# A change to a kernel

A Trainium2 kernel in raw Bass for eight cores. Each change is traced through the code before it is run; then its result is given, and at the end why.

## The inputs

From the reference program:

~~~python
D_MODEL = 1024
BATCH = 8
SEQ = 2048
DEPTH = 4
DEC_BATCH = 128
DEC_SEQ = 1
PAST_LEN = 16384
W_A = D_MODEL
W_B = D_MODEL
W_C = 2 * D_MODEL
POOL_WINDOWS = (2, 4, 8, 16)
POOL_GROUPS = 4
POOL_GW = W_A // POOL_GROUPS
POOL_CTX = 15
SGU_GROUPS = 4
SGU_GW = W_B // SGU_GROUPS
CHUNK = 128
CONV_WIDTH = 3
CONV_CTX = CONV_WIDTH - 1
N_MEM = 256
XA_HEADS = 4
XA_HD = D_MODEL // XA_HEADS
EPS = 1e-6
def setup_inputs(seed: int = 0) -> dict:
    key = jax.random.key(seed)
    ks = jax.random.split(key, 26)
    n_even = (DEPTH + 1) // 2
    n_odd = DEPTH // 2
    def nrm(k, shape, scale=1.0):
        return jax.random.normal(k, shape, jnp.float32) * scale
    return {
        "x_prompt": nrm(ks[0], (BATCH, SEQ, D_MODEL)),
        "x_sample": nrm(ks[1], (DEC_BATCH, DEC_SEQ, D_MODEL)),
        "mem_prompt": nrm(ks[2], (BATCH, N_MEM, D_MODEL)),
        "state_pool": nrm(ks[3], (n_even, DEC_BATCH, POOL_CTX, W_A)),
        "state_conv": nrm(ks[4], (n_odd, DEC_BATCH, CONV_CTX, W_C)),
        "cache_mem_k": nrm(ks[5], (DEPTH, DEC_BATCH, N_MEM, XA_HEADS, XA_HD)),
        "cache_mem_v": nrm(ks[6], (DEPTH, DEC_BATCH, N_MEM, XA_HEADS, XA_HD)),
        "norm_mix_g": 1.0 + nrm(ks[7], (DEPTH, D_MODEL), 0.05),
        "norm_xattn_g": 1.0 + nrm(ks[8], (DEPTH, D_MODEL), 0.05),
        "norm_mem_g": 1.0 + nrm(ks[9], (DEPTH, D_MODEL), 0.05),
        "w_in_ab": nrm(ks[10], (n_even, D_MODEL, 2 * W_A + 3 * W_B), D_MODEL ** -0.5),
        "pool_maps": nrm(ks[11], (n_even, POOL_GROUPS, POOL_GW, POOL_GW), POOL_GW ** -0.5),
        "pool_scale": 0.5 + nrm(ks[12], (n_even, W_A), 0.05),
        "sgu_w": nrm(ks[13], (n_even, SGU_GROUPS, CHUNK, CHUNK), CHUNK ** -0.5),
        "sgu_b": 1.0 + nrm(ks[14], (n_even, SGU_GROUPS, CHUNK), 0.1),
        "sgu_g": 1.0 + nrm(ks[15], (n_even, W_B), 0.05),
        "w_out_ab": nrm(ks[16], (n_even, W_A + W_B, D_MODEL), (W_A + W_B) ** -0.5),
        "w_in_c": nrm(ks[17], (n_odd, D_MODEL, 4 * W_C), D_MODEL ** -0.5),
        "conv_w": nrm(ks[18], (n_odd, CONV_WIDTH, W_C), CONV_WIDTH ** -0.5),
        "w_out_c": nrm(ks[19], (n_odd, W_C, D_MODEL), W_C ** -0.5),
        "w_q": nrm(ks[20], (DEPTH, D_MODEL, D_MODEL), D_MODEL ** -0.5),
        "w_k": nrm(ks[21], (DEPTH, D_MODEL, D_MODEL), D_MODEL ** -0.5),
        "w_v": nrm(ks[22], (DEPTH, D_MODEL, D_MODEL), D_MODEL ** -0.5),
        "w_o": nrm(ks[23], (DEPTH, D_MODEL, D_MODEL), D_MODEL ** -0.5),
        "norm_final_g": 1.0 + nrm(ks[24], (D_MODEL,), 0.05),
    }
~~~

## The kernel

This version passes the check below. Parts that the changes do not touch are left out, as marked.

~~~python
from contextlib import ExitStack
import numpy as np
import concourse.bass as bass
import concourse.mybir as mybir
from concourse.bass_utils import run_bass_kernel_spmd
F32 = mybir.dt.float32
BF16 = mybir.dt.bfloat16
I32 = mybir.dt.int32
AF = mybir.ActivationFunctionType
ALU = mybir.AluOpType
AX = mybir.AxisListType
NCORES = 8
D = 1024
SEQ = 2048
NS = 16
NT = SEQ + NS
DEPTH = 4
EPS = 1e-6
BLK = [(0, 512), (512, 512), (1024, 512), (1536, 256), (1792, 256 + NS)]
LEN = [512, 512, 512, 256, 256]
MIX = [0, 4, 1, 2, 3]
POOL_W = (2, 4, 8, 16)
NW = 8
NC = 4
HALO = 16
class Tally:
    def __init__(self):
        self.value = {}
        self.table = {}
        self.bank = {}
        self.sem = None
    def begin(self, sem):
        self.value = {}
        self.sem = sem
    def sig(self, name, *key):
        self.value[name] = self.value.get(name, 0) + 1
        self.table[key] = (name, self.value[name])
        return (self.sem[name] if self.sem else None), 1
    def dma(self, name, *key):
        self.value[name] = self.value.get(name, 0) + 16
        self.table[key] = (name, self.value[name])
        return (self.sem[name] if self.sem else None), 16
    def note(self, name, *key):
        self.table[key] = (name, self.value.get(name, 0))
    def at(self, *key):
        if self.sem is None:
            return None, 0
        name, value = self.table[key]
        return self.sem[name], value
class Waiter:
    def __init__(self, eng):
        self.eng = eng
        self.seen = {}
    def wait_ge(self, sem, value):
        if sem is None or self.seen.get(id(sem), 0) >= value:
            return
        self.seen[id(sem)] = value
        self.eng.wait_ge(sem, value)
class Dry:
    def then_inc(self, sem, n):
        return self
    def wait_ge(self, sem, value):
        return self
    def op(self, *args, **kw):
        return self
    matmul = transpose = activation = dma_start = memset = affine_select = iota = op
    tensor_copy = tensor_tensor = tensor_scalar = scalar_tensor_tensor = tensor_reduce = reciprocal = op
def build_program():
    nc = bass.Bass("TRN2", target_bir_lowering=False)
    def din(name, shape):
        return nc.dram_tensor(name, list(shape), F32, kind="ExternalInput").ap()
    def dout(name, shape):
        return nc.dram_tensor(name, list(shape), F32, kind="ExternalOutput").ap()
# ... lines 74 to 88 left out
    mn_d = nc.dram_tensor("mn", [DEPTH, 128, 2048], BF16, kind="Internal").ap()
    with ExitStack() as st:
        def sb(name, shape, dt):
            return st.enter_context(nc.sbuf_tensor(name, list(shape), dt))
        XP = sb("XP", [128, 8, NT], F32)
        H = sb("H", [128, 8, NT], BF16)
        YA = sb("YA", [128, 8, NT], BF16)
        WB = sb("WB", [128, NW, 2048], BF16)
        SCR = sb("SCR", [128, 4096], F32)
        SQ = sb("SQ", [128, 2, 1024], BF16)
        KV = sb("KV", [128, 4096], BF16)
        PADS = sb("PADS", [128, 4096], BF16)
        RS = sb("RS", [128, 2, 512], F32)
        GV = sb("GV", [128, 216], F32)
        onesb = sb("onesb", [128, 128], BF16)
        ident = sb("ident", [128, 128], BF16)
        INVT = sb("INVT", [128, 4, 16], F32)
        EO = sb("EO", [128, 800], F32)
        SE = sb("SE", [128, 256], F32)
        SPB = sb("SPB", [128, 256], BF16)
        VST = sb("VST", [128, 2], F32)
        NM = sb("NM", [128, 2, 4], F32)
        SM = sb("SM", [128, 2, 4], F32)
        RC = sb("RC", [128, 2, 4], F32)
        SN = sb("SN", [128, 3], F32)
        HD = sb("HD", [128, 2, 16], F32)
        PS2 = sb("PS2", [128, 2, NS], F32)
        WSC = sb("WSC", [16, 4], F32)
        EPSC = sb("EPSC", [128, 1], F32)
        PSA = st.enter_context(nc.psum_tensor("PSA", [128, 8, 512], F32))
        EOb = EO[:].bitcast(BF16)
        WT = EOb[:, 0:512].rearrange("p (g t) -> p g t", g=4)
        DG = EOb[0:16, 512:576].rearrange("p (g t) -> p g t", g=4)
        XO = EO[:, 288:544].rearrange("p (c x) -> p c x", c=8)
        CSUM = EO[:, 544:672].rearrange("p (c s) -> p c s", c=8)
        SCX = EO[:, 0:512].rearrange("p (c r s) -> p c r s", c=16, r=2)
        CO = EO[:, 512:800].rearrange("p (c x) -> p c x", c=16)
        SCb = SCR[:].bitcast(BF16)
        VN = SCb[:, 0:2048].rearrange("p (a c) -> p a c", a=2)
        JK = SCb[:, 2048:3072].rearrange("p (a c) -> p a c", a=2)
        GVT = SCR[:, 1536:2560]
        BS8 = SCR[:, 2560:3584].rearrange("p (c t) -> p c t", c=8)
        WTS = SCR[:, 3584:4096].rearrange("p (g t) -> p g t", g=4)
        SG = SCb[:, 0:2048].rearrange("p (a c) -> p a c", a=4)
        XA = SCR[:, 0:2112].rearrange("p (a j c) -> p a j c", a=2, j=2)
        PT1 = SCR[:, 2112:2640]
        PT2 = SCR[:, 2640:3168]
        POOLED = SQ[:].rearrange("p a (j c) -> p a j c", j=2)
        CG = SCR[:, 0:1024].rearrange("p (a c) -> p a c", a=2)
        CX = SCR[:, 1024:2052].rearrange("p (a c) -> p a c", a=2)
        CV = SCR[:, 2052:3076].rearrange("p (a c) -> p a c", a=2)
        KT = KV[:, 0:2048].rearrange("p (d m) -> p d m", d=8)
        VM = KV[:, 2048:4096].rearrange("p (a c) -> p a c", a=2)
        SPOOL = KV[:].bitcast(F32)[:, 0:1920].rearrange("p (c s r) -> p c s r", c=8, s=NS)
        QPAD = PADS[:, 0:2048].rearrange("p (c x) -> p c x", c=8)
        PPAD = PADS[:, 2048:4096].rearrange("p (c x) -> p c x", c=8)
        MNT = PADS[:, 2048:4096].rearrange("p (k m) -> p k m", k=8)
        MEM = PADS[:].bitcast(F32).rearrange("p (k m) -> p k m", k=8)
        MNS = SQ[:].rearrange("p a c -> p (a c)").rearrange("p (k m) -> p k m", k=8)
        NSV = SQ[:].rearrange("p a c -> p (a c)").bitcast(F32)[0:16, :]
        YAf = YA[:].rearrange("p a b -> p (a b)")
        QT = YAf[:, 0:4096].rearrange("p (d c) -> p d c", d=8)
        PT = YAf[:, 4096:8192].rearrange("p (d c) -> p d c", d=8)
        PTOK = YAf[:, 8192:12288].rearrange("p (t c) -> p t c", t=4)
        E32 = YAf[:, 12288:16384].bitcast(F32).rearrange("p (a c) -> p a c", a=2)
        def gcol(c):
            return GV[:, c:c + 1]
        def cols(b):
            t0, n = BLK[b]
            return slice(t0, t0 + n)
        def bankb(b):
            return PSA[:, b, :].bitcast(BF16)
        def cache_unit(k):
            return SCb[:, (k % NC) * 2048:(k % NC) * 2048 + 2048]
        def tiles(b):
            return [(BLK[b][0] + k * 128) // 128 for k in range(LEN[b] // 128)]
        def block_of(ti):
            return ti // 4 if ti < 12 else (3 if ti < 14 else 4)
        def stage_before(n):
            if n % 2:
                return ("ya out" if (n // 2) % 2 == 0 else "c1 out"), n // 2
            return "o out", n // 2 - 1
        def gain_base(n):
            return 112 if n == 2 * DEPTH else (32 if n % 2 else 0) + (n // 2) * 8
        FIRST = {1: (1, 0), 2: (1, 1), 4: (2, 0), 5: (2, 1), 7: (3, 0), 8: (3, 1), 10: (4, 0), 11: (4, 1),
                 13: ("mem", 0), 14: ("mem", 1)}
        T = Tally()
        T.rs = {}
        def pe_program(pe):
# ... lines 178 to 180 left out
            nw = [0]
            pend = []
            count = [0]
            def open_bank(b):
                if b in free:
                    q.wait_ge(*T.at(*free[b]))
            def next_bank(*key):
                b = ring[0]
                ring[0] = (b + 1) % 6
                T.bank[key] = b
                open_bank(b)
                return b
            def next_pair(*key):
                b = ring[0] + ring[0] % 2
                b = 0 if b == 6 else b
                ring[0] = (b + 2) % 6
                T.bank[key] = b
                open_bank(b)
                open_bank(b + 1)
                return b
            def weights(nk=8, ncol=256):
                n = nw[0]
                nw[0] += 1
                return n, WB[:, n % NW, 0:nk * ncol].rearrange("p (a b) -> p a b", a=nk)
            def loaded(w):
                q.wait_ge(*T.at("weights", w[0]))
                return w[1]
            def release(w):
                T.note("pe_done", "weights read", w[0])
            def norm_pair(n, b, p):
                width = 256 if n == "mem" else BLK[b][1]
                q.wait_ge(*T.at("square", n, b, p))
                if p == 0:
                    open_bank(7)
                for c in range(2):
                    mm = pe.matmul(PSA[:, 7, 0:width], lhsT=onesb[:], rhs=SQ[:, p % 2, c * width:(c + 1) * width],
                                   start=(p == 0 and c == 0), stop=(p == 3 and c == 1))
                mm.then_inc(*T.sig("pe_done", "norm sum", n, b, p))
                free[7] = ("norm ln", n, b)
            def step():
                count[0] += 1
                while pend and pend[0][0] + 3 <= count[0]:
                    norm_pair(*pend.pop(0)[1])
            def flush():
                while pend:
                    norm_pair(*pend.pop(0)[1])
            def group(key, w, c0, src, b, by, nk=8):
                n = BLK[b][1]
                wv = loaded(w)
                k = next_bank(*key)
                for kc in range(nk):
                    mm = pe.matmul(PSA[:, k, 0:n], lhsT=wv[:, kc, c0:c0 + 128], rhs=src[:, kc], start=(kc == 0), stop=(kc == nk - 1))
                mm.then_inc(*T.sig("pe_done", *key))
                free[k] = by
                step()
            def h_block(b):
                return H[:, :, cols(b)]
            def ya_block(b):
                return YA[:, :, cols(b)]
            def out_proj(tag, i, ready):
                for pr in range(4):
                    w = weights()
                    for jj in range(2):
                        fc = pr * 2 + jj
                        for b in range(5):
                            q.wait_ge(*T.at(*ready(b)))
                            group((tag, i, fc, b), w, jj * 128, ya_block(b), b, ("res", tag, i, fc, b))
                    release(w)
            def out_feature(tag, i, n, w, src, fc, b):
                group((tag, i, fc, b), w[fc // 2], (fc % 2) * 128, src, b, ("res", tag, i, fc, b))
                if fc % 2:
                    pend.append((count[0], (n, b, fc // 2)))
            def out_proj_blocks(tag, i, n, ready):
                w = [weights() for _ in range(4)]
                for b in MIX:
                    q.wait_ge(*T.at(*ready(b)))
                    for fc in range(8):
                        out_feature(tag, i, n, w, ya_block(b), fc, b)
                for u in w:
                    release(u)
            def mem_kv(i, pr):
                q.wait_ge(*T.at("mem norm loaded", i))
                w = weights()
                wv = loaded(w)
                k = next_bank("kv", i, 0, pr)
                for jj in range(2):
                    for kc in range(8):
                        mm = pe.matmul(PSA[:, k, jj * 256:(jj + 1) * 256], lhsT=wv[:, kc, jj * 128:(jj + 1) * 128], rhs=MNT[:, kc, :],
                                       start=(kc == 0), stop=(kc == 7))
                mm.then_inc(*T.sig("pe_done", "kv", i, 0, pr))
                free[k] = ("kv out", i, 0, pr)
                release(w)
                w = weights()
                wv = loaded(w)
                k = next_bank("kv", i, 1, pr)
                for mt in range(2):
                    for kc in range(8):
                        mm = pe.matmul(PSA[:, k, mt * 256:(mt + 1) * 256], lhsT=MNT[:, kc, mt * 128:(mt + 1) * 128], rhs=wv[:, kc, :],
                                       start=(kc == 0), stop=(kc == 7))
                mm.then_inc(*T.sig("pe_done", "kv", i, 1, pr))
                free[k] = ("kv out", i, 1, pr)
                release(w)
            def v_proj(i, ti, w):
                t0, m = ti * 128, (128 if ti < 16 else NS)
                q.wait_ge(*T.at("h", 2 * i, block_of(ti)))
                k = next_pair("v", i, ti)
                for qd in range(4):
                    wv = loaded(w[qd])
                    for kc in range(8):
                        mm = pe.matmul(PSA[0:m, k + qd // 2, (qd % 2) * 256:(qd % 2) * 256 + 256], lhsT=H[:, kc, t0:t0 + m],
                                       rhs=wv[:, kc, :], start=(kc == 0), stop=(kc == 7))
                mm.then_inc(*T.sig("pe_done", "v", i, ti))
                free[k] = free[k + 1] = ("v normed", i, ti)
# ... lines 294 to 307 left out
            def even_layer(i):
# ... lines 309 to 312 left out
                for ti in range(17):
                    v_proj(i, ti, w)
                    if i == 0 and ti in FIRST:
                        what, half = FIRST[ti]
                        for p in (2 * half, 2 * half + 1):
# ... lines 318 to 321 left out
                for u in w:
                    release(u)
                v_mix(i, 16)
                for pr in range(4):
                    wg, wu = weights(), weights()
                    for jj in range(2):
                        cc = pr * 2 + jj
                        for b in range(5):
                            group(("gb", i, cc, b), wg, jj * 128, h_block(b), b, ("gb silu", i, cc, b))
                            group(("u", i, cc, b), wu, jj * 128, h_block(b), b, ("yb", i, cc, b))
                    release(wg)
                    release(wu)
                out_proj("yb out", i, lambda b: ("yb", i, 7, b))
                def ya_map(g, b, wm):
                    q.wait_ge(*T.at("pooled", i, g, b))
                    for jj in range(2):
                        cc = g * 2 + jj
                        group(("map", i, cc, b), wm, jj * 128, POOLED[:, b % 2, :, 0:BLK[b][1]], b, ("ya", i, cc, b), nk=2)
                for g in range(4):
                    wx, wga, wm = weights(), weights(), weights(2, 256)
                    for b in range(5):
                        for jj in range(2):
                            group(("xa", i, g * 2 + jj, b), wx, jj * 128, h_block(b), b, ("xa copy", i, g * 2 + jj, b))
                        for jj in range(2):
                            group(("ga", i, g * 2 + jj, b), wga, jj * 128, h_block(b), b, ("ga silu", i, g * 2 + jj, b))
                        if b:
                            ya_map(g, b - 1, wm)
                    release(wx)
                    release(wga)
                    mem_kv(i, g)
                    ya_map(g, 4, wm)
                    release(wm)
                out_proj_blocks("ya out", i, 2 * i + 1, lambda b: ("ya", i, 7, b))
            def odd_layer(i):
                for half in range(2):
                    for pr in range(4):
                        w = [weights() for _ in range(4)]
                        for jj in range(2):
                            fc = half * 8 + pr * 2 + jj
                            for b in range(5):
                                q.wait_ge(*T.at("h", 2 * i, b))
                                group(("cg", i, fc, b), w[0], jj * 128, h_block(b), b, ("cg copy", i, fc, b))
                                group(("xc", i, fc, b), w[1], jj * 128, h_block(b), b, ("cx", i, fc, b))
                                group(("bg", i, fc, b), w[2], jj * 128, h_block(b), b, ("bg mult", i, fc, b))
                                group(("g", i, fc, b), w[3], jj * 128, h_block(b), b, ("g silu", i, fc, b))
                        for u in w:
                            release(u)
                        if half:
                            mem_kv(i, pr)
                    if half == 0:
                        out_proj("c0 out", i, lambda b: ("yc", i, 7, b))
                    else:
                        out_proj_blocks("c1 out", i, 2 * i + 1, lambda b: ("yc", i, 15, b))
            def q_proj(i, dc, b, w):
                q.wait_ge(*T.at("h", 2 * i + 1, b))
                group(("q", i, dc, b), w[dc // 2], (dc % 2) * 128, h_block(b), b, ("q copy", i, dc, b))
            def scores(i, ti):
                b = block_of(ti)
                c0 = ti * 128 - BLK[b][0]
                q.wait_ge(*T.at("q copy", i, 7, b))
                q.wait_ge(*T.at("kt", i, 3))
                k = next_pair("scores", i, ti)
                for h in range(4):
                    for dcc in range(2):
                        mm = pe.matmul(PSA[:, k + h // 2, (h % 2) * 256:(h % 2) * 256 + 256], lhsT=QT[:, 2 * h + dcc, c0:c0 + 128],
                                       rhs=KT[:, 2 * h + dcc, :], start=(dcc == 0), stop=(dcc == 1))
                mm.then_inc(*T.sig("pe_done", "scores", i, ti))
                free[k] = free[k + 1] = ("exp", i, ti)
            def p_transpose(i, ti):
                b = block_of(ti)
                tl = ti - BLK[b][0] // 128
                q.wait_ge(*T.at("p act", i, ti))
                q.wait_ge(*T.at("p dve", i, ti))
                k = next_bank("p transpose", i, ti)
                for j in range(8):
                    mm = pe.transpose(out=bankb(k)[:, j * 128:(j + 1) * 128], in_=PTOK[:, tl, j * 128:(j + 1) * 128], identity=ident[:])
                mm.then_inc(*T.sig("pe_done", "p transpose", i, ti))
                free[k] = ("pt", i, ti)
            def pv(i, dc, b):
                q.wait_ge(*T.at("pt", i, tiles(b)[-1]))
                q.wait_ge(*T.at("vm", i, 3))
                k = next_bank("pv", i, dc, b)
                for mt in range(2):
                    mm = pe.matmul(PSA[:, k, 0:LEN[b]], lhsT=VM[:, mt, dc * 128:(dc + 1) * 128], rhs=PT[:, 2 * (dc // 2) + mt, 0:LEN[b]],
                                   start=(mt == 0), stop=(mt == 1))
                mm.then_inc(*T.sig("pe_done", "pv", i, dc, b))
                free[k] = ("o", i, dc, b)
            def cache(i, k):
# ... lines 410 to 416 left out
                for c in range(2):
                    for h in range(4):
                        if k < NS:
                            mm = pe.matmul(PSA[32 * h:32 * h + 16, 6, 0:256], lhsT=QPAD[:, 2 * h + c, s * 16:(s + 1) * 16],
                                           rhs=cu[:, (2 * h + c) * 256:(2 * h + c + 1) * 256],
                                           start=(s == 0 and c == 0), stop=(s == NS - 1 and c == 1))
                        else:
                            mm = pe.matmul(PSA[32 * h:32 * h + 16, 6, 256:512], lhsT=PPAD[:, 2 * h + c, s * 16:(s + 1) * 16],
                                           rhs=cu[:, c * 1024 + h * 256:c * 1024 + (h + 1) * 256],
                                           start=(s == 0 and c == 0), stop=(s == NS - 1 and c == 1))
                mm.then_inc(*T.sig("pe_done", "cache read", i, k))
                free[6] = ("so", i)
            def sample_transpose(i, what):
                q.wait_ge(*T.at(what, i))
                k = next_bank(what + " transpose", i)
                for c in range(2):
                    mm = pe.transpose(out=bankb(k)[:, c * 128:(c + 1) * 128], in_=SPB[:, c * 128:(c + 1) * 128], identity=ident[:])
                mm.then_inc(*T.sig("pe_done", what + " transpose", i))
                free[k] = (("p pad", i) if what == "sp" else ("so back", i))
            def attention(i):
# ... lines 437 to 454 left out
                for b in range(4):
                    for dc in range(8):
                        if b < 3:
                            q_proj(i, dc, b + 1, wq)
                        if dc < len(tiles(b)):
                            p_transpose(i, tiles(b)[dc])
                        if b < 3 and dc % 2:
                            cache(i, k)
                            k += 1
                    if b == 2:
                        for u in wq:
                            release(u)
                    if b == 3:
                        flush()
# ... lines 469 to 477 left out
                    for fc in range(8):
                        if b < 3 and fc % 2 == 0 and fc // 2 < len(tiles(b + 1)):
                            scores(i, tiles(b + 1)[fc // 2])
                        if fc == 0:
                            q.wait_ge(*T.at("o", i, 6, b))
                            q.wait_ge(*T.at("o", i, 7, b))
                        out_feature("o out", i, n, wo, h_block(b), fc, b)
                        if (b in (0, 2) and fc % 2) or (b == 3 and fc < 6):
                            cache(i, k)
                            k += 1
                        if b == 1 and fc == 5:
                            sample_transpose(i, "sp")
                sample_transpose(i, "so")
# ... lines 491 to 493 left out
                for u in wo:
                    release(u)
            q.wait_ge(*T.at("constants"))
            for i in range(DEPTH):
# ... lines 498 to 503 left out
        def act_program(act):
            q = Waiter(act)
            sq_free = {}
            rs_free = {}
            nrs = [0]
            def evict(out, key, src, func, done, scale=1.0):
                q.wait_ge(*T.at(*key))
                act.activation(out=out, in_=src, func=func, scale=scale).then_inc(*T.sig("act_done", *done))
            def square(n, b, p):
                if n == "mem":
                    width, src = 256, MEM[:, 2 * p:2 * p + 2, :]
                    q.wait_ge(*T.at("mem loaded"))
                else:
                    width, src = BLK[b][1], XP[:, 2 * p:2 * p + 2, cols(b)]
                    if n:
                        tag, i = stage_before(n)
                        q.wait_ge(*T.at("res", tag, i, 2 * p + 1, b))
                    else:
                        q.wait_ge(*T.at("x loaded", b))
                if p % 2 in sq_free:
                    q.wait_ge(*T.at(*sq_free[p % 2]))
                act.activation(out=SQ[:, p % 2, 0:2 * width].rearrange("p (a c) -> p a c", a=2), in_=src, func=AF.Square).then_inc(
                    *T.sig("act_done", "square", n, b, p))
                sq_free[p % 2] = ("norm sum", n, b, p)
            def norm_rs(n, b):
                width = 256 if n == "mem" else BLK[b][1]
                r = nrs[0] % 2
                nrs[0] += 1
                T.rs[n, b] = r
                q.wait_ge(*T.at("norm sum", n, b, 3))
                if r in rs_free:
                    q.wait_ge(*T.at(*rs_free[r]))
                act.activation(out=RS[:, r, 0:width], in_=PSA[:, 7, 0:width], func=AF.Ln, bias=EPSC[:, 0:1], scale=1.0 / D).then_inc(
# ... lines 537 to 541 left out
            def out_proj_norms(n):
                for j, b in enumerate(MIX):
                    square(n, b, 0)
                    square(n, b, 1)
                    square(n, b, 2)
                    square(n, b, 3)
                    if j < 4:
                        norm_rs(n, b)
            def mem_kv(i, pr):
                for which in range(2):
                    k = T.bank.get(("kv", i, which, pr), 0)
                    if pr:
                        q.wait_ge(*T.at("kv stored", i, which, pr - 1))
                        q.wait_ge(*T.at("vm" if which else "kt", i, pr - 1))
                    elif i == 0:
                        q.wait_ge(*T.at("mem norm", DEPTH - 1))
                    evict(RS[:, which, :], ("kv", i, which, pr), PSA[:, k, :], AF.Copy, ("kv out", i, which, pr))
                    rs_free[which] = ("kv stored", i, which, pr)
            def even_layer(i):
# ... lines 561 to 566 left out
                for ti in range(17):
# ... lines 568 to 581 left out
                    act.activation(out=vst, in_=vst, func=AF.Exp, scale=-0.5).then_inc(*T.sig("act_done", "v rs", i, ti))
                    if i and ti == 0:
                        norm_rs(2 * i, 4)
                    if i == 0 and ti in FIRST:
                        what, half = FIRST[ti]
                        n, b = ("mem", 0) if what == "mem" else (0, what)
# ... lines 588 to 623 left out
            def odd_layer(i):
                cw0 = 120 + (i // 2) * 48
                for fc in range(16):
                    for b in range(5):
                        n, e = BLK[b][1], fc * 5 + b
                        k = T.bank.get(("cg", i, fc, b), 0)
                        if e >= 2:
                            q.wait_ge(*T.at("cx", i, (e - 2) // 5, (e - 2) % 5))
                        evict(CG[:, e % 2, 0:n], ("cg", i, fc, b), PSA[:, k, 0:n], AF.Copy, ("cg copy", i, fc, b))
                        if e == 0:
                            norm_rs(2 * i, 4)
                        if e >= 2:
                            q.wait_ge(*T.at("yc", i, (e - 2) // 5, (e - 2) % 5))
                        q.wait_ge(*T.at("conv halo", i, fc, b))
                        evict(CV[:, e % 2, 0:LEN[b]], ("cx", i, fc, b), CX[:, e % 2, 0:LEN[b]], AF.Copy, ("conv 0", i, fc, b),
                              scale=gcol(cw0 + fc))
                        k = T.bank.get(("g", i, fc, b), 0)
                        evict(YA[:, fc % 8, cols(b)], ("g", i, fc, b), PSA[:, k, 0:n], AF.Silu, ("g silu", i, fc, b))
                    if fc >= 8 and fc % 2:
                        mem_kv(i, (fc - 8) // 2)
                out_proj_norms(2 * i + 1)
            def q_copy(i, dc, b):
                k = T.bank.get(("q", i, dc, b), 0)
                n = BLK[b][1]
                evict(QT[:, dc, 0:n], ("q", i, dc, b), PSA[:, k, 0:n], AF.Copy, ("q copy", i, dc, b), scale=0.0625)
            def exp(i, ti):
                par, tl = ti % 2, ti - BLK[block_of(ti)][0] // 128
                k = T.bank.get(("scores", i, ti), 0)
                q.wait_ge(*T.at("max", i, ti))
                for h in range(4):
                    act.activation(out=E32[:, par, h * 256:(h + 1) * 256], in_=PSA[:, k + h // 2, (h % 2) * 256:(h % 2) * 256 + 256],
                                   func=AF.Exp, bias=NM[:, par, h:h + 1], accum_out=SM[:, par, h:h + 1]).then_inc(
                        *T.sig("act_done", "exp", i, ti))
            def p_norm(i, ti):
                par, tl = ti % 2, ti - BLK[block_of(ti)][0] // 128
                q.wait_ge(*T.at("sum inverse", i, ti))
                for h in (2, 3):
                    act.activation(out=PTOK[:, tl, h * 256:(h + 1) * 256], in_=E32[:, par, h * 256:(h + 1) * 256], func=AF.Copy,
                                   scale=RC[:, par, h:h + 1]).then_inc(*T.sig("act_done", "p act", i, ti))
            def o_copy(i, dc, b):
                k = T.bank.get(("pv", i, dc, b), 0)
                t0 = BLK[b][0]
                evict(H[:, dc, t0:t0 + LEN[b]], ("pv", i, dc, b), PSA[:, k, 0:LEN[b]], AF.Copy, ("o", i, dc, b))
            def attention(i):
# ... lines 668 to 682 left out
                for b in range(4):
                    if b < 3:
                        for dc in range(8):
                            q_copy(i, dc, b + 1)
                            if dc == 2 and b:
                                norm_rs(n, b - 1)
                    else:
# ... lines 690 to 692 left out
                    for tl in range(4):
                        if b < 3 and tl < len(tiles(b + 1)):
                            exp(i, tiles(b + 1)[tl])
                            p_norm(i, tiles(b + 1)[tl])
                        if b == 1 and tl == 0:
                            q.wait_ge(*T.at("s max", i))
                            act.activation(out=SE[:], in_=PSA[:, 6, 0:256], func=AF.Exp, bias=SN[:, 0:1], accum_out=SN[:, 1:2]).then_inc(
# ... lines 700 to 715 left out
        def dve_program(dve):
            q = Waiter(dve)
            last_body = []
            def h_chunk(n, b, kc):
                if kc == 0:
                    q.wait_ge(*T.at("norm rs", n, b))
                out = XP[:, kc, cols(b)] if n == 2 * DEPTH else H[:, kc, cols(b)]
                dve.scalar_tensor_tensor(out=out, in0=XP[:, kc, cols(b)], scalar=gcol(gain_base(n) + kc),
                                         in1=RS[:, T.rs.get((n, b), 0), 0:BLK[b][1]], op0=ALU.mult, op1=ALU.mult).then_inc(
                    *T.sig("dve_done", "h", n, b))
            def h_all(n, b):
                for kc in range(8):
                    h_chunk(n, b, kc)
            def residual(tag, i, fc, b):
                k = T.bank.get((tag, i, fc, b), 0)
                q.wait_ge(*T.at(tag, i, fc, b))
                dve.tensor_tensor(out=XP[:, fc, cols(b)], in0=PSA[:, k, 0:BLK[b][1]], in1=XP[:, fc, cols(b)], op=ALU.add).then_inc(
                    *T.sig("dve_done", "res", tag, i, fc, b))
            def out_proj(tag, i):
                for fc in range(8):
                    for b in range(5):
                        residual(tag, i, fc, b)
            def out_proj_blocks(tag, i, n):
                for j, b in enumerate(MIX):
                    for fc in range(8):
                        residual(tag, i, fc, b)
                        if j and 3 <= fc < 7:
                            h_chunk(n, MIX[j - 1], 2 * (fc - 3))
                            h_chunk(n, MIX[j - 1], 2 * (fc - 3) + 1)
            def mem_kv(i, pr):
                for which, name in enumerate(("kt", "vm")):
                    q.wait_ge(*T.at("kv out", i, which, pr))
                    out = VM[:, :, pr * 256:(pr + 1) * 256] if which else KT[:, 2 * pr:2 * pr + 2, :]
                    dve.tensor_copy(out=out, in_=RS[:, which, :].rearrange("p (a c) -> p a c", a=2)).then_inc(
                        *T.sig("dve_done", name, i, pr))
            def mem_norm(l):
                if l == 0:
                    q.wait_ge(*T.at("norm rs", "mem", 0))
                    q.wait_ge(*T.at("nsv stored", 0))
                else:
                    q.wait_ge(*T.at("mem norm stored", l - 1))
                for kc in range(8):
                    dve.scalar_tensor_tensor(out=MNS[:, kc, :], in0=MEM[:, kc, :], scalar=gcol(64 + l * 8 + kc),
                                             in1=RS[:, T.rs.get(("mem", 0), 0), 0:256], op0=ALU.mult, op1=ALU.mult).then_inc(
                        *T.sig("dve_done", "mem norm", l))
# ... lines 761 to 776 left out
            def v_bias(i, ti):
                k = T.bank.get(("v mix", i, ti), 0)
                q.wait_ge(*T.at("v mix", i, ti))
                m = 128 if ti < 16 else NS
                mix = PSA[:, k:k + 2, :].rearrange("p a (c t) -> p (a c) t", c=4)
                if ti < 16:
                    op = dve.tensor_tensor(out=YA[:, :, ti * 128:(ti + 1) * 128], in0=mix, in1=BS8, op=ALU.add)
                else:
                    for cc in range(8):
                        op = dve.tensor_scalar(out=YA[:, cc, SEQ:NT], in0=mix[:, cc, 0:NS], scalar1=BS8[:, cc, 0:1], scalar2=None,
                                               op0=ALU.add)
                op.then_inc(*T.sig("dve_done", "v bias", i, ti))
            def pool(i, g, b):
# ... lines 790 to 795 left out
                for jj in range(2):
                    cc = g * 2 + jj
                    q.wait_ge(*T.at("xa copy", i, cc, b))
                    if jj == 0:
                        if e >= 2:
                            q.wait_ge(*T.at("map", i, ((e - 2) // 5) * 2 + 1, (e - 2) % 5))
                        else:
                            q.wait_ge(*T.at("nsv stored", i))
# ... lines 804 to 807 left out
                    cur, sh, lo = x[:, jj, :], 1, 0
                    while sh < w:
                        nxt = PT2 if sh in (2, 8) else PT1
                        lo += sh
# ... lines 812 to 837 left out
                else:
                    T.note("dve_done", "pooled", i, g, b)
                    dve.tensor_copy(out=XA[:, 1 - par, :, 0:HALO], in_=x[:, :, n:n + HALO]).then_inc(*T.sig("dve_done", "halo", i, g, b))
                    q.wait_ge(*T.at("halo", i, g, b))
            def ya(i, g, b):
                for jj in range(2):
                    cc = g * 2 + jj
                    k = T.bank.get(("map", i, cc, b), 0)
                    q.wait_ge(*T.at("map", i, cc, b))
                    q.wait_ge(*T.at("ga silu", i, cc, b))
                    dve.scalar_tensor_tensor(out=YA[:, cc, cols(b)], in0=PSA[:, k, 0:BLK[b][1]], scalar=gcol(96 + (i // 2) * 8 + cc),
                                             in1=YA[:, cc, cols(b)], op0=ALU.mult, op1=ALU.mult).then_inc(
                        *T.sig("dve_done", "ya", i, cc, b))
            def even_layer(i):
                if i == 0:
                    h_all(0, 0)
                q.wait_ge(*T.at("sgu_w0 loaded", i))
                for g in range(4):
                    dve.tensor_scalar(out=DG[:, g, :], in0=ident[0:16, 0:16], scalar1=WSC[:, g:g + 1], scalar2=None,
                                      op0=ALU.mult).then_inc(*T.sig("dve_done", "sgu diag", i))
                for ti in range(17):
                    v_norm(i, ti)
                    if i == 0 and ti in FIRST and FIRST[ti][1] and FIRST[ti][0] != "mem":
                        h_all(0, FIRST[ti][0])
                    if i and ti == 0:
                        h_all(2 * i, 4)
                    if ti:
# ... lines 865 to 870 left out
                for cc in range(8):
                    for b in range(5):
                        n = BLK[b][1]
                        sg = SG[:, (cc * 5 + b) % 4, 0:n]
                        k = T.bank.get(("u", i, cc, b), 0)
                        q.wait_ge(*T.at("v bias", i, 16))
                        q.wait_ge(*T.at("gb silu", i, cc, b))
                        dve.tensor_tensor(out=sg, in0=sg, in1=YA[:, cc, cols(b)], op=ALU.mult).then_inc(
                            *T.sig("dve_done", "gate", i, cc, b))
                        q.wait_ge(*T.at("gate", i, cc, b))
                        q.wait_ge(*T.at("u", i, cc, b))
                        dve.tensor_tensor(out=YA[:, cc, cols(b)], in0=PSA[:, k, 0:n], in1=sg, op=ALU.mult).then_inc(
                            *T.sig("dve_done", "yb", i, cc, b))
                    if i == 0 and cc % 2 == 0:
                        mem_norm(cc // 2)
                out_proj("yb out", i)
                for g in range(4):
                    for b in range(5):
                        pool(i, g, b)
                        if b:
                            ya(i, g, b - 1)
                    mem_kv(i, g)
                    ya(i, g, 4)
                T.note("dve_done", "scratch read", i)
                out_proj_blocks("ya out", i, 2 * i + 1)
            def conv(i, fc, b):
                cw = 120 + (i // 2) * 48 + fc
                n, e = BLK[b][1], fc * 5 + b
                par, m = e % 2, LEN[b]
                cx, cv = CX[:, par, :], CV[:, par, :]
                if b == 0:
                    dve.memset(cx[:, 0:2], 0.0).then_inc(*T.sig("dve_done", "conv halo", i, fc, 0))
                    q.wait_ge(*T.at("conv halo", i, fc, 0))
                q.wait_ge(*T.at("cg copy", i, fc, b))
                q.wait_ge(*T.at("xc", i, fc, b))
                if e >= 2:
                    q.wait_ge(*T.at("conv 0", i, (e - 2) // 5, (e - 2) % 5))
                k = T.bank.get(("xc", i, fc, b), 0)
                dve.tensor_tensor(out=cx[:, 2:2 + n], in0=PSA[:, k, 0:n], in1=CG[:, par, 0:n], op=ALU.mult).then_inc(
                    *T.sig("dve_done", "cx", i, fc, b))
                q.wait_ge(*T.at("cx", i, fc, b))
                if b < 4:
                    if e >= 1:
                        q.wait_ge(*T.at("conv 0", i, (e - 1) // 5, (e - 1) % 5))
                    dve.tensor_copy(out=CX[:, 1 - par, 0:2], in_=cx[:, m:m + 2]).then_inc(*T.sig("dve_done", "conv halo", i, fc, b + 1))
                    q.wait_ge(*T.at("conv halo", i, fc, b + 1))
                else:
                    dve.tensor_copy(out=CO[:, fc, :], in_=cx[:, m:m + 18]).then_inc(*T.sig("dve_done", "conv rows", i, fc))
                    dve.tensor_scalar(out=cv[:, m:n], in0=SCX[:, fc, 0, :], scalar1=gcol(cw), scalar2=None, op0=ALU.mult).then_inc(
                        *T.sig("dve_done", "conv s", i, fc, 0))
                    q.wait_ge(*T.at("conv s", i, fc, 0))
                    dve.scalar_tensor_tensor(out=cv[:, m:n], in0=SCX[:, fc, 1, :], scalar=gcol(cw + 16), in1=cv[:, m:n], op0=ALU.mult,
                                             op1=ALU.add).then_inc(*T.sig("dve_done", "conv s", i, fc, 1))
                    q.wait_ge(*T.at("conv s", i, fc, 1))
                    dve.scalar_tensor_tensor(out=cv[:, m:n], in0=cx[:, 2 + m:2 + n], scalar=gcol(cw + 32), in1=cv[:, m:n], op0=ALU.mult,
                                             op1=ALU.add).then_inc(*T.sig("dve_done", "conv s", i, fc, 2))
                q.wait_ge(*T.at("conv 0", i, fc, b))
                for r in (1, 2):
                    dve.scalar_tensor_tensor(out=cv[:, 0:m], in0=cx[:, r:r + m], scalar=gcol(cw + 16 * r), in1=cv[:, 0:m], op0=ALU.mult,
                                             op1=ALU.add).then_inc(*T.sig("dve_done", "conv", i, fc, b, r))
                    q.wait_ge(*T.at("conv", i, fc, b, r))
                k = T.bank.get(("bg", i, fc, b), 0)
                q.wait_ge(*T.at("bg", i, fc, b))
                dve.tensor_tensor(out=cv[:, 0:n], in0=PSA[:, k, 0:n], in1=cv[:, 0:n], op=ALU.mult).then_inc(
                    *T.sig("dve_done", "bg mult", i, fc, b))
                q.wait_ge(*T.at("bg mult", i, fc, b))
                q.wait_ge(*T.at("g silu", i, fc, b))
                dve.tensor_tensor(out=YA[:, fc % 8, cols(b)], in0=YA[:, fc % 8, cols(b)], in1=cv[:, 0:n], op=ALU.mult).then_inc(
                    *T.sig("dve_done", "yc", i, fc, b))
            def odd_layer(i):
                q.wait_ge(*T.at("sconv loaded", i))
                for half in range(2):
                    for f8 in range(8):
                        for b in range(5):
                            if half == 0 and f8 == 0 and b == 0:
                                h_all(2 * i, 4)
                            conv(i, half * 8 + f8, b)
                        if half and f8 % 2:
                            mem_kv(i, f8 // 2)
                    if half == 0:
                        out_proj("c0 out", i)
                T.note("dve_done", "scratch read", i)
                out_proj_blocks("c1 out", i, 2 * i + 1)
            def row_max(i, ti):
                par = ti % 2
                k = T.bank.get(("scores", i, ti), 0)
                q.wait_ge(*T.at("scores", i, ti))
                dve.tensor_reduce(out=NM[:, par, :], in_=PSA[:, k:k + 2, :].rearrange("p a (h m) -> p (a h) m", h=2), axis=AX.X, op=ALU.max,
                                  negate=True).then_inc(*T.sig("dve_done", "max", i, ti))
            def p_norm(i, ti):
                par, tl = ti % 2, ti - BLK[block_of(ti)][0] // 128
                q.wait_ge(*T.at("exp", i, ti))
                dve.reciprocal(out=RC[:, par, :], in_=SM[:, par, :]).then_inc(*T.sig("dve_done", "sum inverse", i, ti))
                q.wait_ge(*T.at("sum inverse", i, ti))
                for h in range(2):
                    dve.tensor_scalar(out=PTOK[:, tl, h * 256:(h + 1) * 256], in0=E32[:, par, h * 256:(h + 1) * 256],
                                      scalar1=RC[:, par, h:h + 1], scalar2=None, op0=ALU.mult).then_inc(
                        *T.sig("dve_done", "p dve", i, ti))
            def pt_copy(i, ti):
                b = block_of(ti)
                c0 = ti * 128 - BLK[b][0]
                k = T.bank.get(("p transpose", i, ti), 0)
                q.wait_ge(*T.at("p transpose", i, ti))
                dve.tensor_copy(out=PT[:, :, c0:c0 + 128], in_=bankb(k).rearrange("p (d t) -> p d t", d=8)).then_inc(
                    *T.sig("dve_done", "pt", i, ti))
            def o_copy(i, dc, b):
                k = T.bank.get(("pv", i, dc, b), 0)
                t0 = BLK[b][0]
                q.wait_ge(*T.at("pv", i, dc, b))
                dve.tensor_copy(out=H[:, dc, t0:t0 + LEN[b]], in_=PSA[:, k, 0:LEN[b]]).then_inc(*T.sig("dve_done", "o", i, dc, b))
            def attention(i):
# ... lines 982 to 996 left out
                for b in range(4):
# ... lines 998 to 1003 left out
                    for tl in range(4):
# ... lines 1005 to 1012 left out
                        if b == 1 and tl == 1:
                            q.wait_ge(*T.at("s exp", i))
                            dve.reciprocal(out=SN[:, 2:3], in_=SN[:, 1:2]).then_inc(*T.sig("dve_done", "s inverse", i))
                            q.wait_ge(*T.at("s inverse", i))
                            dve.tensor_scalar(out=SPB[:], in0=SE[:], scalar1=SN[:, 2:3], scalar2=None, op0=ALU.mult).then_inc(
                                *T.sig("dve_done", "sp", i))
                        residual("o out", i, 2 * tl, b)
# ... lines 1020 to 1039 left out
            for g, w in enumerate(POOL_W):
                dve.tensor_scalar(out=INVT[:, g, :], in0=HD[:, 0, :], scalar1=float(w), scalar2=None, op0=ALU.min).then_inc(
                    *T.sig("dve_done", "counts", g))
            q.wait_ge(*T.at("counts", 3))
# ... lines 1044 to 1086 left out
        MIXER_UNITS = [4 + 8 + 4 + 20 + 4, 16 + 4 + 24 + 4]
        def pool_program(pool):
            q = Waiter(pool)
            units = weight_units()
            nw = [0]
            def load(count):
                for _ in range(count):
                    n = nw[0]
                    nw[0] += 1
                    src, size = next(units)
                    if n >= NW:
                        q.wait_ge(*T.at("weights read", n - NW))
                    pool.dma_start(out=WB[:, n % NW, 0:size], in_=src).then_inc(*T.dma("w%d" % (n % NW), "weights", n))
            def cache(i, k):
                if k >= NC:
                    q.wait_ge(*T.at("cache read", i, k - NC))
                src = ck_d[i, k] if k < NS else cv_d[i, k - NS]
                pool.dma_start(out=cache_unit(k), in_=src).then_inc(*T.dma("c%d" % (k % NC), "cache", i, k))
# ... lines 1105 to 1133 left out
            def move(sem, key, out, in_):
                sp.dma_start(out=out, in_=in_).then_inc(*T.dma(sem, *key))
            def even_loads(i):
                j = i // 2
                if i:
                    q.wait_ge(*T.at("cache read", i - 1, 2 * NS - 1))
                move("sgu_w_in", ("sgu_w loaded", i), WTS, sgu_w_d[j])
                move("sgu_in", ("sgu rows loaded", i), GVT, sgu_g_d[j].partition_broadcast(128))
                move("sgu_in", ("sgu rows loaded", i), SCR[:, 2560:3584], sgu_b_d[j].partition_broadcast(128))
                move("wsc_in", ("sgu_w0 loaded", i), WSC[:], sgu_w0_d[j].partition_broadcast(16))
            def spool_load(i):
                j = i // 2
                if i:
                    q.wait_ge(*T.at("pv", i - 1, 7, 3))
                move("spool_in", ("spool loaded", i), SPOOL, spool_f[j])
                move("state_out", ("history stored", i), nps_h[j], spool_d[j][:, 1:15, :])
            def mem_norm_load(i):
                if i:
                    q.wait_ge(*T.at("cache read", i - 1, 2 * NS - 1))
                else:
                    q.wait_ge(*T.at("mem norm", DEPTH - 1))
                q.wait_ge(*T.at("mem norm stored", DEPTH - 1))
                move("mn_in", ("mem norm loaded", i), PADS[:, 2048:4096], mn_d[i])
            def kv_stores(i):
                for pr in range(4):
                    for which in range(2):
                        q.wait_ge(*T.at("kv out", i, which, pr))
                        out = nmv_d[i, pr] if which else nmk_d[i][:, 2 * pr:2 * pr + 2, :]
                        move("kv_out%d" % which, ("kv stored", i, which, pr), out, RS[:, which, :].rearrange("p (a c) -> p a c", a=2))
            def x_load(b):
                move("x_in%d" % b, ("x loaded", b), XP[:, :, cols(b)], x_d[:, :, cols(b)])
# ... lines 1165 to 1209 left out
        T.begin({name: st.enter_context(nc.semaphore(name)) for name in sorted(T.value)})
        block = st.enter_context(nc.Block())
        @block.tensor
        def _(eng):
            pe_program(eng)
        @block.scalar
        def _(eng):
            act_program(eng)
        @block.vector
        def _(eng):
            dve_program(eng)
        @block.gpsimd
        def _(eng):
            pool_program(eng)
        @block.sync
        def _(eng):
            sp_program(eng)
    return nc
_CACHE = {}
def kernel(**inputs):
# ... lines 1230 to 1234 left out
    def units(w):
        *lead, r, c = w.shape
        t = w.reshape(*lead, 8, 128, c // 256, 256)
        k = len(lead)
        return f(t.transpose(*range(k), k + 2, k + 1, k, k + 3)).reshape(*lead, c // 256, 128, 2048)
    def chunks(g):
        return g.reshape(-1, 128).T
# ... lines 1242 to 1268 left out
    R = res.results
    def tokens(r, lead):
        k = r.ndim - 3
        return f(r.transpose(*range(k), k + 2, k + 1, k)).reshape(*r.shape[:k], r.shape[k + 2], -1)
# ... lines 1273 to 1284 left out
~~~

## The check

Each version is built for the chip and then run in the instruction-level simulator with its race detector on. The run must end, and the outputs must be finite and agree with the reference within bounds. A version can fail by a data race, a semaphore race, a deadlock, NaN or inf, wrong values, a read of memory that it has not written, or a refusal by the build. The simulator fills memory that was never written with NaN and refuses most reads of bytes that still belong to an earlier tile.

## Change 1, to the kernel above

~~~diff
--- before.py
+++ after.py
@@ -219,7 +219,7 @@
                 free[7] = ("norm ln", n, b)
             def step():
                 count[0] += 1
-                while pend and pend[0][0] + 3 <= count[0]:
+                while pend and pend[0][0] + (3 if BLK[pend[0][1][1]][1] == 512 else 4) <= count[0]:
                     norm_pair(*pend.pop(0)[1])
             def flush():
                 while pend:
@@ -250,12 +250,14 @@
                 group((tag, i, fc, b), w[fc // 2], (fc % 2) * 128, src, b, ("res", tag, i, fc, b))
                 if fc % 2:
                     pend.append((count[0], (n, b, fc // 2)))
-            def out_proj_blocks(tag, i, n, ready):
+            def out_proj_blocks(tag, i, n, ready, between=None):
                 w = [weights() for _ in range(4)]
                 for b in MIX:
                     q.wait_ge(*T.at(*ready(b)))
                     for fc in range(8):
                         out_feature(tag, i, n, w, ya_block(b), fc, b)
+                        if between and b == 0 and fc == 2:
+                            between()
                 for u in w:
                     release(u)
             def mem_kv(i, pr):
@@ -349,9 +351,13 @@
                     release(wx)
                     release(wga)
                     mem_kv(i, g)
-                    ya_map(g, 4, wm)
+                    if g < 3:
+                        ya_map(g, 4, wm)
+                        release(wm)
+                def last_map():
+                    ya_map(3, 4, wm)
                     release(wm)
-                out_proj_blocks("ya out", i, 2 * i + 1, lambda b: ("ya", i, 7, b))
+                out_proj_blocks("ya out", i, 2 * i + 1, lambda b: ("ya", i, 7, b), last_map)
             def odd_layer(i):
                 for half in range(2):
                     for pr in range(4):
@@ -518,6 +524,8 @@
                     if n:
                         tag, i = stage_before(n)
                         q.wait_ge(*T.at("res", tag, i, 2 * p + 1, b))
+                        if tag == "ya out" and b == 0:
+                            q.wait_ge(*T.at("map", i, 7, 4))
                     else:
                         q.wait_ge(*T.at("x loaded", b))
                 if p % 2 in sq_free:
@@ -735,10 +743,12 @@
                 for fc in range(8):
                     for b in range(5):
                         residual(tag, i, fc, b)
-            def out_proj_blocks(tag, i, n):
+            def out_proj_blocks(tag, i, n, between=None):
                 for j, b in enumerate(MIX):
                     for fc in range(8):
                         residual(tag, i, fc, b)
+                        if between and b == 0 and fc == 2:
+                            between()
                         if j and 3 <= fc < 7:
                             h_chunk(n, MIX[j - 1], 2 * (fc - 3))
                             h_chunk(n, MIX[j - 1], 2 * (fc - 3) + 1)
@@ -890,9 +900,10 @@
                         if b:
                             ya(i, g, b - 1)
                     mem_kv(i, g)
-                    ya(i, g, 4)
+                    if g < 3:
+                        ya(i, g, 4)
                 T.note("dve_done", "scratch read", i)
-                out_proj_blocks("ya out", i, 2 * i + 1)
+                out_proj_blocks("ya out", i, 2 * i + 1, lambda: ya(i, 3, 4))
             def conv(i, fc, b):
                 cw = 120 + (i // 2) * 48 + fc
                 n, e = BLK[b][1], fc * 5 + b
~~~

### Trace

1. The diff by hunk.
 - `step`: the delay before a queued `norm_pair` becomes 4 groups for blocks whose `BLK` width is not 512 (blocks 3 and 4). Touches PSUM bank 7, SQ.
 - PE `out_proj_blocks`: new `between`, called after `fc == 2` of block 0.
 - PE `even_layer`: `ya_map(3, 4, wm)` and `release(wm)` move into that call. Touches SQ slot 0 (as POOLED), the bank ring and WB release notes.
 - ACT `square`: an extra wait on `("map", i, 7, 4)` for "ya out", block 0.
 - DVE `out_proj_blocks`: the same `between`.
 - DVE `even_layer`: `ya(i, 3, 4)` moves behind residual `fc == 2` of block 0, hence also behind the "scratch read" note.

2. Can `pend[0][1][1]` index BLK wrongly? `out_feature` appends `(n, b, fc // 2)`, so the element is a block number. If the left-out lines 318-321 queue memory norms, FIRST pairs "mem" with b = 0 on the ACT side, also an integer; those lines are not guessed at further. Widths are 512, 512, 512, 256, 272, so blocks 3 and 4 get 4.

3. Does the moved map sit ahead of the norm that depends on it? Let fc1 of block 0 end at count c, with `(c, (n, 0, 0))` appended after its `step()`. Then fc2 gives c+1, map cc=6 gives c+2, and map cc=7 issues its matmuls, attaches `T.sig("pe_done", "map", i, 7, 4)` and then steps to c+3. Block 0 has width 512, so `norm_pair(n, 0, 0)` pops there, after the map. It waits on `square(n, 0, 0)`, which waits on the map and on residual fc1; both are already issued on PE. The margin is nil, but the order is right: `mm.then_inc` precedes `step()` in `group`.

4. SQ slot 0. The map reads `POOLED[:, b % 2, ...]`, with b = 4 slot 0. `square` p=0 writes `SQ[:, 0]`. Formerly residual fc1 implied the map; now it does not. The added `q.wait_ge(*T.at("map", i, 7, 4))` supplies the order. Map cc=6 is earlier on PE, and the Trainium skill's TensorE page says matmuls complete in program order, so the cc=7 count covers it. Slot 1 was last read by map b=3, issued before fc0, and square p=1 waits on residual fc3. The condition `tag == "ya out"` gives n = 2i+1 with i even, the very layers with a pool map. Slot 0 stays intact until the map has read it.

5. Who writes POOLED slot 0 before the late read? DVE `pool(i, 3, 4)`; PE still waits on `("pooled", i, 3, 4)` inside `ya_map`. DVE runs pool(3,4), ya(3,3), mem_kv(3), then residuals 0, 1, 2, so the signal does not depend on the moved work.

6. The bank ring. The group order is now xa6, xa7, ga6, ga7 (b=4), map6, map7 (b=3), kv0, kv1, fc0, fc1, fc2, map6, map7 (b=4), fc3, and so on. Over six banks: fc0 reuses ga6's, fc1 ga7's, fc2 the bank of map6 b=3, the new map6 that of map7 b=3, the new map7 kv0's, fc3 kv1's. Their release keys are "ga silu", "ya" for b=3 and "kv out". All are reached by ACT or DVE before the residuals of block 0 begin. Later, fc7 reuses map6's bank and waits on `ya(6, 4)`, which DVE executes right after residual fc2. Block 4's fc0 reuses map7's and waits on `ya(7, 4)`. No cycle forms, and each bank is reopened only through `open_bank`.

7. DVE `ya(i, 3, 4)`: is its input there, and does a reader come too early? It waits on "map" and "ga silu", and multiplies YA[:, 6 and 7, 1792:2064] in place. The PE at that time reads only columns 0:512. MIX is [0, 4, 1, 2, 3], so block 4 comes second, and its `ready(4)` is `("ya", i, 7, 4)`, now signalled at the moved place. DVE signals it without needing block 4. The operands are unchanged: one PSUM tensor, one SBUF tensor and a gain column.

8. The "scratch read" note now precedes `ya(3, 4)`. It protects SCR, which the cache units refill. `ya` reads PSA, GV and YA, and writes YA; none aliases SCR. The last SCR accesses on DVE, in pool(3,4), come before the note. QT lies over YA, but its copies wait on q matmuls, which PE issues after having waited on `ya(7, 4)`. The later ACT writes are therefore still ordered.

9. Weights. Let wm of g=3 be unit n; kv units are n+1 and n+2, the out projection n+3 to n+6. With eight slots, n+3 needs n-5 (wm of g=2, released by `ya_map(2, 4)`), and n+6 needs n-2 (wx). Unit n+8 is the first to need wm. It is no unit of this projection, so the late release cannot starve fc0 to fc2. The note may include the count of `norm_pair(n, 0, 0)`, since that pops inside the last step; that norm needs only the map and residual 1. Waits on `pe_done` are monotone in one engine's order, so the larger count for n merely makes the one for n+1 redundant. `pool_program` is partly left out, but this dependence needs no later unit.

10. The delay of 4 in `out_proj_blocks`. Block 4's p=3 is queued at count c, and pops after fc3 of block 1 (c+4) instead of fc2. DVE calls `h_chunk(n, 4, 0)` after residual fc3 and waits on "norm rs". PE issues group fc3 before the pop, and its bank dates from fc5 of block 4, whose residual is past. ACT's square p=3 needs residual fc7 of block 4, also past. Is bank 7 safe? `norm_pair` p=0 of block 1 is queued at c+2, behind in the FIFO, and `open_bank(7)` waits on "norm ln" of block 4. Both delays keep FIFO order.

11. The delay at block 3, last in MIX. p=1 is queued at fc3 and pops at fc7 exactly (four steps). p=2 and p=3 remain, the same set as with a delay of 3. In an odd layer after attention, if block 4 ended the projection, p=3 would pop after cg, xc, bg, g rather than after bg. ACT's `norm_rs(2i, 4)` after the first cg then waits one more group; the g bank is six groups back, a residual already done. In printed attention code for b == 3, p=1 likewise pops at fc7, before `sample_transpose(i, "so")`, leaving the same pending set. The start and end of attention (437-454, 491-493) are left out. One extra group stays inside the six-bank run-ahead, but that stretch is not fully closed.

12. Tracker keys. `T.at` reads a complete table in the real pass, so ACT's reference to "map" resolves. The closure `last_map` is built after the g loop and holds the wm of g=3.

13. Weighing. The riskiest new access is square p=0 overwriting SQ slot 0 while the moved map reads it; the added wait on `("map", i, 7, 4)` closes it, and `group` places the signal before the step that pops the norm. No race, cycle or stale read was found; the remaining doubt is a stall in unprinted attention code from the longer delay. The forecast is that the version passes.

Verdict before the run: it passes the check (chance of passing: 88 in 100).

### Result

The version passed the check. It also gave the right result on a Trainium2 chip.

## Why change 1 passed

A near version failed with a data race:

~~~text
RaceCondition: Single-core race (core 0)
WRITE(SQ) without proper synchronization with prior op READ(SQ) which is PE instruction #2565, but this WRITE is only synchronized with PE instructions through #2548.
Prior Instruction I-2974 :  PE Matmult out=[dt.float32@PSA_set:[[4096, 128], [1, 272]]] in=[dt.bfloat16@SQ_set:[[2048, 128], [1, 272]], dt.bfloat16@WB_set+2048:[[16384, 128], [1, 128]]] start_tensor_calc=True stop_tensor_calc=False tile_size=(128, 128) tile_position=(0, 0) 
[cut]
~~~

From that version to this one:

~~~diff
--- before.py
+++ after.py
@@ -220,5 +220,5 @@
             def step():
                 count[0] += 1
-                while pend and pend[0][0] + (3 if BLK[pend[0][1][1]][1] == 512 else 5) <= count[0]:
+                while pend and pend[0][0] + (3 if BLK[pend[0][1][1]][1] == 512 else 4) <= count[0]:
                     norm_pair(*pend.pop(0)[1])
             def flush():
@@ -257,5 +257,5 @@
                     for fc in range(8):
                         out_feature(tag, i, n, w, ya_block(b), fc, b)
-                        if between and b == 0 and fc == 3:
+                        if between and b == 0 and fc == 2:
                             between()
                 for u in w:
@@ -525,4 +525,6 @@
                         tag, i = stage_before(n)
                         q.wait_ge(*T.at("res", tag, i, 2 * p + 1, b))
+                        if tag == "ya out" and b == 0:
+                            q.wait_ge(*T.at("map", i, 7, 4))
                     else:
                         q.wait_ge(*T.at("x loaded", b))
@@ -746,5 +748,5 @@
                     for fc in range(8):
                         residual(tag, i, fc, b)
-                        if between and b == 0 and fc == 3:
+                        if between and b == 0 and fc == 2:
                             between()
                         if j and 3 <= fc < 7:
~~~

The place most easily broken is slot 0 of SQ. The moved `ya_map(3, 4, wm)` reads `POOLED[:, b % 2, ...]`, slot 0 for b = 4, while ACT's `square(n, 0, 0)` rewrites that slot after waiting on residual fc1 of block 0. Before the change, the map preceded fc1 on PE, so that wait covered it. Now fc1 comes first, and only `q.wait_ge(*T.at("map", i, 7, 4))` gives the order.

The near version lacks that line and calls `between()` after fc3. Its message names a WRITE(SQ) synchronized with PE through #2548, against a 272-wide matmul reading SQ, #2565. The gap of 17 fits fc1's last matmul, then eight each of fc2 and fc3, then the first map matmul; the message as printed does not show the writer, but only `square` p=0 waits on residual fc1 and then writes that slot, so the count points to it.

The position matters too. The norm pops at c+3: after fc2, map 6, map 7 now, but after fc2, fc3, map 6 there. With the call at fc3, `norm_pair` stands ahead of map 7 on PE, so adding the wait there would close a cycle (not run). The deciding rule comes from the code: a wait covers only PE work up to its count.

The trace in hindsight. The forecast was right. Steps 3 and 4 decided it: the map's increment is attached before the `step()` that pops the norm, and the new ACT wait orders the overwrite. Recounted: c+1, c+2, c+3; the bank ring of step 6; units n-5 and n-2 in step 9; c+4 in step 10. Step 2 left lines 318-321 aside, step 9 leaned on the partly unprinted `pool_program`, and step 11 guessed at attention's unprinted start and end. The pass settles step 11's doubt about a stall from the longer delay, in the simulator and, by the reported right result, on the chip run.

To carry over. When a read of a reused buffer is moved later on its engine, check whether the next writer's wait still counts past it, and whether any instruction queued ahead of the read depends on that writer.
